# A change to a kernel

A Trainium2 kernel in raw Bass. Each change is traced through the code before it is run; then its result is given, and at the end why.

## The inputs

From the reference program:

~~~python
D_MODEL = 1024
BATCH = 1
SEQ = 1024
DEPTH = 1
HEAD_DIM = 64
MIX_WIDTH = D_MODEL
RWKV_WIDTH = 3 * D_MODEL // 8
LRU_WIDTH = D_MODEL // 4
SBA_WIDTH = MIX_WIDTH - RWKV_WIDTH - LRU_WIDTH
RWKV_HEADS = RWKV_WIDTH // HEAD_DIM
LRU_BLOCKS = LRU_WIDTH // HEAD_DIM
SBA_HEADS = SBA_WIDTH // HEAD_DIM
DECAY_RANK = 64
ICLR_RANK = 64
GATE_RANK = 128
RWKV_GN_EPS = 64e-5
CONV_WIDTH = 4
LRU_C = 8.0
SBA_BLOCK = 128
RWKV_COLS = 3 * RWKV_WIDTH + DECAY_RANK + ICLR_RANK + GATE_RANK
LRU_COLS = 2 * LRU_WIDTH
SBA_COLS = 3 * SBA_WIDTH
IN_COLS = RWKV_COLS + LRU_COLS + SBA_COLS
N_EXPERTS = 16
N_GROUPS = 4
EXPERTS_PER_GROUP = N_EXPERTS // N_GROUPS
TOP_K = 2
D_EXPERT = 512
MOE_BLOCK = 256
ALPHA = (2.0 * DEPTH) ** 0.25
BETA = (8.0 * DEPTH) ** -0.25
LN_EPS = 1e-5
RMS_EPS = 1e-6
kernel_name = 'hymba_rwkv7_rglru_stickbreak_grouped_moe'
~~~

The reference program's inputs, by name, type and shape:

~~~text
x: float32 [1, 1024, 1024]
w_in: float32 [1, 1024, 3072]
shift_mu: float32 [1, 1408]
rwkv_w0: float32 [1, 384]
rwkv_w_up: float32 [1, 64, 384]
rwkv_a0: float32 [1, 384]
rwkv_a_up: float32 [1, 64, 384]
rwkv_g_up: float32 [1, 128, 384]
rwkv_k_k: float32 [1, 384]
rwkv_k_a: float32 [1, 384]
rwkv_r_k: float32 [1, 384]
rwkv_ln_g: float32 [1, 384]
rwkv_ln_b: float32 [1, 384]
lru_conv_w: float32 [1, 4, 256]
lru_conv_b: float32 [1, 256]
lru_wa: float32 [1, 4, 64, 64]
lru_ba: float32 [1, 256]
lru_wx: float32 [1, 4, 64, 64]
lru_bx: float32 [1, 256]
lru_lambda: float32 [1, 256]
lru_norm_g: float32 [1, 256]
sba_norm_g: float32 [1, 384]
w_out: float32 [1, 1024, 1024]
ln1_g: float32 [1, 1024]
ln1_b: float32 [1, 1024]
ln2_g: float32 [1, 1024]
ln2_b: float32 [1, 1024]
router_w: float32 [1024, 16]
router_b: float32 [16]
exp_w_gate: float32 [1, 16, 1024, 512]
exp_w_up: float32 [1, 16, 1024, 512]
exp_w_down: float32 [1, 16, 512, 1024]
~~~

## The kernel

This version passes the check below. Parts that the changes do not touch are left out, as marked.

~~~python
import math
from contextlib import ExitStack
import concourse.bass as bass
from concourse import mybir
F32 = mybir.dt.float32
BF16 = mybir.dt.bfloat16
I32 = mybir.dt.int32
U32 = mybir.dt.uint32
U8 = mybir.dt.uint8
ALU = mybir.AluOpType
ACT = mybir.ActivationFunctionType
AX = mybir.AxisListType
D = 1024
S = 1024
P = 128
NT = S // P
KT = D // P
# ... lines 18 to 27 left out
HB = 512
E_N, E_G, G_E, E_F = 16, 4, 4, 512
FT = E_F // P
ALPHA = 2.0 ** 0.25
# ... lines 32 to 35 left out
TURN = [g * G_E + j for j in range(G_E) for g in range(E_G)]
MAXR = 32
EARLY = 7
SLOTS = 10
def wait(e, sem, v):
    if v > 0:
        e.wait_ge(sem, v)
def layer_kernel(nc, t, out):
    ctx = ExitStack()
    with ctx:
# ... lines 46 to 70 left out
        TT = sb("TT", [P, 3, S])
        SQ = sb("SQ", [P, 9, S])
        YT = sb("YT", [P, KT, S])
# ... lines 74 to 91 left out
        PS = [ctx.enter_context(nc.psum_tensor(f"PS{i}", [P, 2 * HB], F32)) for i in range(4)]
# ... lines 93 to 108 left out
        s_pq, s_pk, s_pz, s_pm = [sem(f"delta_{x}_in_psum") for x in ("products", "rows", "z", "level")]
# ... lines 110 to 118 left out
        s_n1d, s_n1a = sem("norm1_dve"), sem("norm1_act")
        s_lgp, s_lga, s_lgw = sem("logit_parts_in_psum"), sem("logit_parts_copied_act"), sem("folded_weights_dve")
        s_wt, s_xq, s_eg = sem("w_outT_loaded"), sem("xT_loaded_again"), sem("two_experts_chosen")
        s_rtw, s_csp, s_csd = sem("router_weights_scaled"), sem("router_sums_in_psum"), sem("router_consts_dve")
        s_lgt, s_lgd = sem("logit_shift"), sem("logits_done")
        s_rpool, s_q, s_qd, s_qa, s_qp = [sem(f"router_{x}") for x in ("pool", "chain", "dve", "act", "pe")]
        s_tab = sem("block_table_ready")
        s_gh, s_gp, s_gates = sem("gate_one_hots"), sem("gates_in_psum"), sem("block_gates_ready")
        s_acc, s_put, s_gc = sem("sums_initialized"), sem("scatter_tokens_picked"), sem("block_gate_picked")
        s_hot, s_idp, s_idx, s_x1d = [sem(x) for x in ("dispatch_one_hots", "tokens_in_psum", "block_tokens", "x1_stored")]
        s_pick = sem("block_tokens_picked")
        s_third = [*s_w, *[sem(f"weight_thirds_loaded{k}") for k in range(4, 6)], *s_xr[2:6]]
        s_xg, s_xgp, s_ta, s_td = sem("block_rows"), sem("block_transposed"), sem("xgT_act"), sem("xgT_dve")
        s_g1, s_u1, s_si, s_hd = sem("gate_in_psum"), sem("up_in_psum"), sem("silu_done"), sem("hidden_done")
        s_htp, s_htd, s_y1 = sem("hidden_transposed"), sem("hiddenT_copied"), sem("down_in_psum")
        s_hd2, s_htp2, s_hta = sem("hidden_done_2"), sem("hidden_transposed_2"), sem("hiddenT_copied_2_act")
# ... lines 135 to 228 left out
        def pair_act(e, p, after):
            n, r = FIRST_PAIR + 2 * p, FIRST_PAIR + 2 * p - LRU_T
            A, B = pair_rows(p)
            wait(e, s_mp, 5 * p + 1)
            wait(e, s_pd, r)
            e.copy(A[:, 0:HB], quarter(p, 0)).then_inc(s_me, 1)
# ... lines 235 to 241 left out
        def pair_dve(e, p, after):
            n, r = FIRST_PAIR + 2 * p, FIRST_PAIR + 2 * p - LRU_T
            A, B = pair_rows(p)
# ... lines 245 to 317 left out
        def proj_act(e, n):
            wait(e, s_pp, n + 1)
            if n < LRU_T:
                e.copy(YT[:, 3 + n, :], PS[n % 2][:, :]).then_inc(s_pe, 1)
# ... lines 322 to 327 left out
            elif n < CT:
                e.copy(SQ[:, n - RW_END, :], PS[n % 2][:, :]).then_inc(s_pe, 1)
            else:
                e.copy(SV[:, n - CT, :], PS[n % 2][:, 0:SBA_W]).then_inc(s_pe, 1)
# ... lines 332 to 340 left out
        def lru_dve(e, u):
            A, B, Cc, Dd, G, X = lru_bufs(u)
            n = [0]
            def step(ins):
                ins.then_inc(s_ld[u], 1)
                n[0] += 1
                return n[0]
# ... lines 348 to 387 left out
        def lru_act(e, u, part):
            A, B, Cc, Dd, G, X = lru_bufs(u)
# ... lines 390 to 422 left out
            e.activation(X, B, ACT.Ln, scale=2.0).then_inc(s_la, 1)
# ... lines 424 to 434 left out
        def lru_pe(e, u, part):
            A, B = lru_bufs(u)[0:2]
# ... lines 437 to 497 left out
            def step(ins):
                ins.then_inc(s_rd, 1)
                n[0] += 1
# ... lines 501 to 562 left out
        def masks_pool(e):
# ... lines 564 to 566 left out
            e.iota(jf, [[1, P]], base=0, channel_multiplier=0).then_inc(s_iota, 1)
# ... lines 568 to 570 left out
            e.affine_select(out=begin[:, :], in_=begin[:, :], compare_op=ALU.not_equal, fill=1.0, base=HB - P,
                            pattern=[[-1, HB]], channel_multiplier=1).then_inc(s_masks, 1)
# ... lines 573 to 577 left out
            def step(ins):
                ins.then_inc(s_own, 1)
                n[0] += 1
                e.wait_ge(s_own, n[0])
# ... lines 582 to 655 left out
        def mats_pool(e):
# ... lines 657 to 663 left out
            for b in range(NB):
                tk, _ = tile_of(b)
# ... lines 666 to 689 left out
        def keep_clock(e, bank, n):
            for _ in range(n):
                e.matmul(bank, identb[:, :], restart[:, 0:bank.shape[1]], start=True, stop=True)
# ... lines 693 to 728 left out
        def state_dve(e, b, c):
            j = 2 * b + c
            _, ck = tile_of(b)
# ... lines 732 to 736 left out
        def mats_pe(e, b):
# ... lines 738 to 760 left out
            def rows(g, bank):
                for k, src in enumerate((KS[:, g, :] if g < 2 else KB[:, g, tk], RW[:, 6 + g, tk], BKC[:, 0, g, :], BKC[:, 1, g, :])):
                    ins = e.transpose(RB(bank)[:, k * P:(k + 1) * P], src, ident[:, :])
                ins.then_inc(s_pk, 1)
# ... lines 765 to 831 left out
        def mats_act(e, b):
            yield
            def rows(g, bank):
                wait(e, s_pk, 3 * b + g + 1)
                e.copy(BUF[:, g, KK:KKC + 1, :], RB(bank).rearrange("p (k c) -> p k c", k=4)).then_inc(s_tok, 1)
            def level(lv):
                wait(e, s_pm, b * NM1 + lv)
                e.copy(blocks(M1), spread(PS[2 + lv % 2])).then_inc(s_m1, 1)
# ... lines 840 to 857 left out
            e.copy(JG[:, :, :], PS[3][:, :].rearrange("p (c x) -> p c x", c=2)[:, :, 0:2 * GC]).then_inc(s_wy, 1)
            yield
            wait(e, s_pj, b + 1)
            e.copy(JG[:, :, :], PS[3][:, :].rearrange("p (c x) -> p c x", c=2)[:, :, 0:2 * GC]).then_inc(s_jg, 1)
# ... lines 862 to 1018 left out
        def sba_turned(e, u, hh):
            if 0 <= u < NU:
# ... lines 1021 to 1023 left out
                e.copy(AT2[u % 2][:, hh, 0:w], PS[1][:, 0:w]).then_inc(s_bt, 1)
# ... lines 1025 to 1140 left out
        parts = TT[:, 1, :]
        RX = RW[:, 8:11, :].rearrange("p a b -> p (a b)")
        roff = [0]
        def small(n):
            a = roff[0]
            roff[0] += n
            return RX[:, a:a + n]
        ones, onesb, beforeb = small(P), small(P // 2).bitcast(BF16), small(P // 2).bitcast(BF16)
        rt_w = small(KT * E_N)
        rt_b = small(E_N)
        rt_bias, rt_sums, rt_const = small(KT * E_N), small(2 * E_N), small(2 * E_N)
        stats, mv = small(2 * 12).rearrange("p (b c) -> p b c", b=2), small((NT + 2) * 4).rearrange("p (b c) -> p b c", b=NT + 2)
        gate = small(2 * NT).rearrange("p (k i) -> p k i", k=2)
        gate_rest = small(2 * NT)
# ... lines 1155 to 1161 stand in the diff
        cur_tok, put_tok = small(1).bitcast(U32), small(1).bitcast(U32)
        cur_gate = small(1)
        last_tok, last_at = small(2), small(2)
        last_rows = small(2).bitcast(U32)
        rev4 = small(G_E)
        earlier, rank_of = small(G_E * G_E), small(2 * G_E)
        NORM_D, NORM_A = 6, 3
        def over(x, n):
            return x.rearrange("p (m o) -> p m o", o=1).broadcast_to([P, x.shape[1], n])
        def under(x, n):
            return x.rearrange("p (o m) -> p o m", o=1).broadcast_to([P, n, x.shape[1]])
        def out_residual(e, i):
# ... lines 1174 to 1179 left out
            e.scalar_tensor_tensor(x, x, ALPHA, PS[i % 2][:, :], ALU.mult, ALU.add).then_inc(s_n1d, 1)
            wait(e, s_n1d, d0 + 1)
            for half in range(2):
                ins = e.bn_stats(st[:, 6 * half:6 * half + 6], x[:, half * HB:(half + 1) * HB])
            ins.then_inc(s_n1d, 1)
            wait(e, s_n1d, d0 + 2)
            e.bn_aggr(m[:, 0:2], st).then_inc(s_n1d, 1)
        def out_shift(e, i):
            m = mv[:, i, :]
            wait(e, s_n1d, NORM_D * i + 3)
            wait(e, s_n1a, NORM_A * i + 2)
            e.scalar_tensor_tensor(m[:, 3:4], m[:, 0:1], -1.0, m[:, 2:3], ALU.mult, ALU.mult).then_inc(s_n1d, 1)
        def out_gain(e, i):
# ... lines 1193 to 1195 left out
            e.tensor_tensor(x1, x1, LN1[0], ALU.mult).then_inc(s_n1d, 1)
        def out_bias(e, i):
            x1 = X1[:, i, :]
            wait(e, s_n1d, NORM_D * i + 5)
            e.tensor_tensor(x1, x1, LN1[1], ALU.add).then_inc(s_n1d, 1)
# ... lines 1201 to 1205 left out
        def out_root_act(e, i):
            m, d0, a0 = mv[:, i, :], NORM_D * i, NORM_A * i
            wait(e, s_n1d, d0 + 3)
# ... lines 1209 to 1211 left out
        def out_norm_act(e, i):
            m, d0, a0 = mv[:, i, :], NORM_D * i, NORM_A * i
            wait(e, s_n1d, d0 + 4)
            wait(e, s_n1a, a0 + 2)
            e.activation(X1[:, i, :], XR[i % 6], ACT.Identity, scale=m[:, 2:3], bias=m[:, 3:4]).then_inc(s_n1a, 1)
        def store_x1(e, i):
            wait(e, s_n1d, NORM_D * (i + 1))
# ... lines 1219 to 1222 left out
        def mixed_sp(e):
# ... lines 1224 to 1232 left out
            for k in range(2):
                e.dma_start(LN1[k], t["ln"][k:k + 1, :].broadcast_to([P, D])).then_inc(s_rc, 16)
# ... lines 1235 to 1244 left out
            e.dma_start(rt_b, t["router_b"].broadcast_to([P, E_N])).then_inc(s_rc, 16)
# ... lines 1246 to 1253 left out
            wait(e, s_lgp, 1)
# ... lines 1255 to 1257 left out
            wait(e, s_lgp, 3)
            for n in range(3):
                load_third(e, n)
        OUT_KT = [3, 4, 5, 6, 7, 0, 1, 2]
        def out_pe(e, i, halves=range(2), kts=OUT_KT):
            for half in halves:
                for kt in kts:
                    if i == 0 and half == 0 and kt == OUT_KT[0]:
                        wait(e, s_ba, BA * NU)
                        wait(e, s_na, 2 * NPAIR - 3)
                        wait(e, s_wo, 16 * 4)
                    if i == 0 and half == 0 and kt == 5:
                        wait(e, s_nd, NPAIR - 1)
                    if i == 0 and half == 0 and kt == 7:
                        wait(e, s_nd, NPAIR)
                        wait(e, s_wo2, 16 * 4)
                    if i == 1 and half == 0 and kt == OUT_KT[0]:
                        wait(e, s_na, 2 * NPAIR)
                    if i >= 2 and half == 0 and kt == OUT_KT[0]:
                        wait(e, s_n1d, NORM_D * (i - 2) + 1)
                    if kt == 0:
                        wait(e, s_f4d, NPAIR if i < NT // 2 else 2 * NPAIR)
                    ins = e.matmul(PS[i % 2][:, half * HB:(half + 1) * HB], YT[:, kt, i * P:(i + 1) * P],
                                   WO[kt][:, half * HB:(half + 1) * HB], start=kt == OUT_KT[0], stop=kt == OUT_KT[-1])
                if kts[-1] == OUT_KT[-1] and half == 1:
                    ins.then_inc(s_op, 1)
        def after_delta_pe(e):
# ... lines 1285 to 1310 left out
            out_pe(e, 4, [0])
            merge_folded_pe(e)
            out_pe(e, 4, [1])
            logit_parts_pe(e)
            out_pe(e, 5, [0])
            merge_logits_pe(e)
            out_pe(e, 5, [1])
            out_pe(e, 6)
# ... lines 1319 to 1326 stand in the diff
            rnorm_root(e, 0)
            rnorm_root(e, 1)
# ... lines 1329 to 1331 left out
            for k in range(2):
                e.mul(LN1[k], LN1[k], ALPHA).then_inc(s_scaled, 1)
# ... lines 1334 to 1355 left out
        def after_delta_dve(e):
# ... lines 1357 to 1388 left out
            for i in range(5, NT - 1):
                out_residual(e, i)
                out_shift(e, i)
                logits_dve(e, i)
                out_gain(e, i)
# ... lines 1394 to 1401 stand in the diff
        def fold_pe(e):
            wait(e, s_lgw, 1)
            wait(e, s_wt, 16 * KT)
            for half in range(2):
                cols = slice(half * HB, (half + 1) * HB)
                for j in range(2):
                    for q in range(4):
                        ins = e.matmul(PS[2][U * q:U * (q + 1), cols], rt_w32[:, 2 * q + j, :], WOT[2 * q + j][:, cols],
                                       start=j == 0, stop=j == 1)
            ins.then_inc(s_lgp, 1)
        def merge_folded_pe(e):
# ... lines 1413 to 1416 left out
            ins.then_inc(s_lgp, 1)
        def logit_parts_pe(e):
            wait(e, s_lgw, 2)
            wait(e, s_xq, 16 * KT)
            for half in range(2):
                cols = slice(half * HB, (half + 1) * HB)
# ... lines 1423 to 1427 left out
            ins.then_inc(s_lgp, 1)
        def merge_logits_pe(e):
# ... lines 1430 to 1433 left out
            ins.then_inc(s_lgp, 1)
        def copy_parts_act(e, k):
            wait(e, s_lgp, 2 * k + 1)
            e.copy(parts, PS[2][:, :]).then_inc(s_lga, 1)
        def folded_dve(e):
            wait(e, s_lgp, 2)
            e.tensor_scalar_mul(folded, by_quarter(PS[3][:, 0:KT * U]), 1.0 / ALPHA).then_inc(s_lgw, 1)
        def raw_logits_dve(e):
            wait(e, s_lgp, 4)
            step(e, e.tensor_copy(te(pm), by_quarter(PS[3][:, HB:HB + NT * U])[:, :, 0:E_N]))
        def router_weights_dve(e):
            by_kt = lambda x: x.rearrange("p (k e) -> p k e", e=E_N)
            wait(e, s_rc, 16 * 4)
            e.tensor_tensor(by_kt(rt_bias), by_kt(rt_w), over(vec[:, V_L1B:V_L1B + KT], E_N), ALU.mult).then_inc(s_rtw, 1)
            e.wait_ge(s_rtw, 1)
            e.tensor_tensor(by_kt(rt_w), by_kt(rt_w), over(vec[:, V_L1G:V_L1G + KT], E_N), ALU.mult).then_inc(s_rtw, 1)
# ... lines 1450 to 1453 left out
            wait(e, s_rpool, 1)
# ... lines 1455 to 1459 left out
        def router_consts_pe(e):
            wait(e, s_rpool, 1)
# ... lines 1462 to 1469 left out
        def logits_dve(e, i):
            m, l = mv[:, i, :], lg[:, i * E_N:(i + 1) * E_N]
            wait(e, s_csd, 2)
            wait(e, s_n1d, NORM_D * i + 4)
# ... lines 1474 to 1478 left out
        am = small(NT * E_N // 2).bitcast(BF16)
        hi, lo = [small(2 * NT * E_G) for _ in range(2)]
        cand, rank4, either = [small(NT * G_E) for _ in range(3)]
        oh4, top = small(2 * NT * G_E), small(2 * NT * G_E)
        oh12, k16_2 = small(2 * NT * E_N), small(2 * NT * E_N)
        oh1, oh2, k16 = oh12[:, 0:NT * E_N], oh12[:, NT * E_N:], k16_2[:, 0:NT * E_N]
        q1, q2, q3, g4 = [small(NT * E_G) for _ in range(4)]
        c8 = [small(NT) for _ in range(3)]
        zero, tail, whole, left, left_sum, whole_sum, n_own, packed, of_expert = [small(E_N) for _ in range(9)]
        n_int, units, quads, thirds_i, extra = [small(E_N).bitcast(I32) for _ in range(5)]
# ... lines 1489 to 1495 stand in the diff
        in_col = YT[:, 1, 2 * NT * NCOL:3 * NT * NCOL].bitcast(BF16).rearrange("p (k c) -> p k c", c=NCOL)
        at = lambda k: YT[:, 1, 3 * NT * NCOL + 2 * NT * k:3 * NT * NCOL + 2 * NT * (k + 1)]
        at_pos, at_own, at_lag, at_first, at_96, at_row96, at_over, at_units = [at(k).bitcast(I32) for k in range(8)]
        at_past, at_fixed, at_roam, at_diff, at_base = [at(k) for k in range(8, 13)]
        gate_hot = YT[:, 2, 0:3 * NT * NCOL].bitcast(BF16).rearrange("p (k v c) -> p k v c", v=3, c=NCOL)
        gate_bf = YT[:, 2, 3 * NT * NCOL:3 * NT * NCOL + 3 * NT].bitcast(BF16).rearrange("p (v k) -> p v k", v=3)
# ... lines 1502 to 1508 stand in the diff
        in_rounds, gates_in = PS[1][:, HB:HB + 2 * NCOL], PS[2][:, 6 * P:6 * P + 3 * NCOL]
        assert roff[0] <= 3 * S
        def te(x):
            return x.rearrange("p (i e) -> p i e", e=E_N)
        def router_pool(e):
# ... lines 1514 to 1523 left out
            e.memset(least[:, 1:], 1.0)
            e.iota(rank_of, [[1, 2], [1, G_E]], base=1 - G_E, channel_multiplier=0, allow_small_or_imprecise_dtypes=True)
# ... lines 1526 to 1532 stand in the diff
                .then_inc(s_rpool, 1)
            e.wait_ge(s_rpool, 1)
            e.affine_select(out=earlier, in_=earlier, compare_op=ALU.is_gt, fill=0.0, base=0,
                            pattern=[[-1, G_E], [1, G_E]], channel_multiplier=0)
            e.affine_select(out=beforeb, in_=onesb, compare_op=ALU.is_gt, fill=0.0, base=0,
                            pattern=[[1, P]], channel_multiplier=-1).then_inc(s_rpool, 1)
        steps = [0]
        def go(ins):
            ins.then_inc(s_q, 1)
            steps[0] += 1
        def step(e, ins):
            go(ins)
            e.wait_ge(s_q, steps[0])
        def quad(x):
            return x.rearrange("p (q e) -> p q e", e=G_E)
        def choose(e, a, b, turn):
            n = b - a
            TTo, RED = e.tensor_tensor, e.tensor_reduce
# ... lines 1551 to 1557 stand in the diff
            TTo(te(lg_), te(lg_), over(top1, E_N), ALU.subtract).then_inc(s_qd, 1)
            if turn == 3:
                out_gain(e, NT - 1)
            e.wait_ge(s_qa, turn)
            duo = lambda x: x.rearrange("p (q h) -> p q h", h=2)
            go(TTo(duo(hi_), quad(pr_)[:, :, 0::2], quad(pr_)[:, :, 1::2], ALU.max))
            step(e, TTo(duo(lo_), quad(pr_)[:, :, 0::2], quad(pr_)[:, :, 1::2], ALU.min))
            go(TTo(over(q1_, 1), duo(hi_)[:, :, 0:1], duo(hi_)[:, :, 1:2], ALU.max))
# ... lines 1566 to 1574 left out
            square = lambda x: x.rearrange("p (i a b) -> p i a b", a=G_E, b=G_E)
            turned = lambda x: x.rearrange("p (i a b) -> p i b a", a=G_E, b=G_E)
            rows = lambda x: x.rearrange("p (i a o) -> p i a o", a=G_E, o=1).broadcast_to([P, n, G_E, G_E])
            cols = lambda x: x.rearrange("p (i o b) -> p i o b", o=1, b=G_E).broadcast_to([P, n, G_E, G_E])
# ... lines 1579 to 1581 left out
            step(e, TTo(te(k16_), te(k16_), under(earlier, n), ALU.mult))
            step(e, TTo(square(pm_), square(k16_), turned(k16_), ALU.subtract))
            step(e, RED(quad(rank_), turned(pm_), AX.X, ALU.add))
            both4 = lambda x: x.rearrange("p (k i b) -> p k i b", k=2, b=G_E)[:, :, a:b, :]
            twice4 = lambda x: x.rearrange("p (o i b) -> p o i b", o=1, b=G_E).broadcast_to([P, 2, n, G_E])
            step(e, TTo(both4(oh4), twice4(rank_),
                        rank_of.rearrange("p (k o b) -> p k o b", k=2, o=1).broadcast_to([P, 2, n, G_E]), ALU.is_equal))
            ohs = [of(oh4[:, k * NT * G_E:(k + 1) * NT * G_E]) for k in range(2)]
# ... lines 1590 to 1614 stand in the diff
            then(e.tensor_copy(early_of[:, :, 2], early_gate))
            then(TTo(early_gate, early_gate, early_of[:, :, 2], ALU.subtract))
            then(e.tensor_copy(early_of[:, :, 3], early_gate))
            then(TTo(early_gate, early_gate, early_of[:, :, 3], ALU.subtract))
# ... lines 1619 to 1630 stand in the diff
            step(e, e.tensor_scalar(empty[:, 0:1], place_f[:, 0:1], 0.0, row_trash, ALU.is_equal, ALU.mult))
            step(e, e.scalar_tensor_tensor(place_f[:, 0:1], early_sum[:, 1:2], float(P), place_f[:, 0:1], ALU.mult, ALU.add))
            e.scalar_tensor_tensor(block_tok[:, 0:1], place_f[:, 0:1], -1.0, empty[:, 0:1], ALU.add, ALU.add)\
# ... lines 1634 to 1642 stand in the diff
            step(e, TTo(picked, picked, under(early_not, 2), ALU.mult))
            ahead(e, s_hd, s_hd2, s_yd, s_htd)
        def router_dve(e):
# ... lines 1646 to 1652 stand in the diff
            step(e, e.tensor_single_scalar(quads, n_int, 7, ALU.logical_shift_right))
            step(e, TTo(whole, quads, least, ALU.max))
            step(e, e.scalar_tensor_tensor(left, whole, -4.0, units, ALU.mult, ALU.add))
            step(e, e.tensor_scalar_max(left, left, 0.0))
            go(e.tensor_tensor_scan(whole_sum, whole, zero, 1.0, ALU.add, ALU.add))
            step(e, e.tensor_tensor_scan(left_sum, left, zero, 0.0, ALU.add, ALU.add))
            step(e, e.scalar_tensor_tensor(thirds_i, left_sum, 43.0, tail, ALU.mult, ALU.add))
            step(e, e.tensor_single_scalar(extra, thirds_i, 7, ALU.logical_shift_right))
            go(e.scalar_tensor_tensor(lag[:, 1:], extra, -3.0, left_sum, ALU.mult, ALU.add))
            step(e, TTo(r_end[:, 1:], whole_sum, extra, ALU.add))
            step(e, TTo(n_own, r_end[:, 1:], r_end[:, 0:E_N], ALU.subtract))
            step(e, e.scalar_tensor_tensor(packed, lag[:, 0:E_N], 32.0, n_own, ALU.mult, ALU.add))
# ... lines 1665 to 1671 stand in the diff
            oh, k2 = oh12, k16_2
            step(e, TTo(both(k2), both(oh), twice(lg), ALU.mult))
            step(e, RED(place, te(k2), AX.X, ALU.add))
            step(e, e.tensor_copy(place_i, place))
            step(e, e.tensor_single_scalar(at_pos, place_i, 12, ALU.logical_shift_right))
            go(e.tensor_scalar(at_own, place_i, 5, 31, ALU.logical_shift_right, ALU.bitwise_and))
            step(e, e.tensor_scalar_mul(at_96, at_pos, 683.0))
            go(e.scalar_tensor_tensor(at_past, at_own, -3.0 * U, at_pos, ALU.mult, ALU.add))
            step(e, e.tensor_single_scalar(at_row96, at_96, 16, ALU.logical_shift_right))
            go(e.tensor_scalar_max(at_over, at_past, 0.0))
            step(e, e.scalar_tensor_tensor(at_fixed, at_row96, float(U), at_pos, ALU.mult, ALU.add))
            go(e.tensor_single_scalar(at_units, at_over, 5, ALU.logical_shift_right))
            step(e, e.tensor_scalar(at_lag, place_i, 10, 3, ALU.logical_shift_right, ALU.bitwise_and))
            step(e, e.scalar_tensor_tensor(at_roam, at_units, 3.0 * U, at_over, ALU.mult, ALU.add))
            go(e.tensor_single_scalar(at_first, place_i, 31, ALU.bitwise_and))
            step(e, e.scalar_tensor_tensor(at_roam, at_lag, float(P), at_roam, ALU.mult, ALU.add))
            go(e.scalar_tensor_tensor(at_base, at_first, float(P), at_roam, ALU.mult, ALU.add))
# ... lines 1689 to 1706 stand in the diff
            step(e, e.tensor_scalar(empty[:, 1:], place_f[:, 1:], 0.0, row_trash, ALU.is_equal, ALU.mult))
            step(e, e.scalar_tensor_tensor(place_f[:, 1:], tiles, float(P), place_f[:, 1:], ALU.mult, ALU.add))
            e.scalar_tensor_tensor(block_tok[:, 1:], place_f[:, 1:], -1.0, empty[:, 1:], ALU.add, ALU.add).then_inc(s_idx, 1)
        def gates_dve(e):
            TTo = e.tensor_tensor
            both_gates = gate.rearrange("p k i -> p (k i)")
# ... lines 1713 to 1720 left out
        def block_gates_dve(e):
# ... lines 1722 to 1725 left out
            TTo(rest, rest, gates_in[:, 2 * NCOL + 1:3 * NCOL], ALU.add).then_inc(s_gates, 1)
        def router_act(e, turn):
            a, b = ((0, 5), (5, EARLY), (EARLY, NT))[turn - 1]
            e.wait_ge(s_qd, (1, 3, 6)[turn - 1])
            e.activation(pr[:, a * E_N:b * E_N], lg[:, a * E_N:b * E_N], ACT.Exp).then_inc(s_qa, 1)
        def early_places_pe(e):
            e.wait_ge(s_qd, 4)
            picks = te(am)[:, 0:EARLY, TURN[0]]
            e.matmul(early_place, beforeb, picks, start=True, stop=False)
            for i in range(1, EARLY):
# ... lines 1736 to 1745 stand in the diff
            e.wait_ge(s_qd, 7)
            for i in range(NT):
                ins = e.matmul(counts, onesb, am[:, i * E_N:(i + 1) * E_N], start=i == 0, stop=i == NT - 1)
            ins.then_inc(s_qp, 1)
            e.matmul(places, beforeb, am, start=True, stop=False)
            for i in range(1, NT):
                ins = e.matmul(places[:, i * E_N:NT * E_N], onesb, am[:, 0:(NT - i) * E_N], start=False, stop=i == NT - 1)
            ins.then_inc(s_qp, 1)
        def tokens_pe(e):
            for n in range(2 * NT):
                if n % NT == 0:
                    e.wait_ge(s_hot, n // NT + 1)
# ... lines 1758 to 1769 left out
        HOLD = [AT_XS, AT_XS + 4, AT_XS + 8, AT_SQ, AT_SQ + 4, AT_RW, AT_RW + 4, AT_KB, AT_KB + 4, AT_SQ + 8]
# ... lines 1771 to 1775 left out
        Xg, XgT, Yb = YT[:, 5, :], YT[:, 6, :], YT[:, 4, :]
        Sg, Hh, HhT = YT[:, 7, 0:HB], YT[:, 7, HB:2 * HB], YT[:, 3, 0:HB]
        def load_third(e, n):
            j, at = n % 3, HOLD[n % SLOTS] * S
            w, width = t[("w_gate", "w_upx", "w_down")[j]], (E_F, E_F, D)[j]
            e.dma_start(ALL[:, at:at + 4 * S].rearrange("p (a f) -> p a f", f=width),
                        w[TURN[n // 3]].rearrange("(a p) f -> p a f", p=P)).then_inc(s_third[n % SLOTS], 16)
# ... lines 1783 to 1789 left out
        def ahead(e, *sems):
            for x in sems:
                e.sem_inc(x)
        def moe_sp(e):
            for i in range(4, NT - 1):
# ... lines 1795 to 1808 stand in the diff
            wait(e, s_tab, 1)
            e.wait_ge(s_y1, table(e, T_END + 1, MAXR, 1) + 1)
            e.sem_inc(s_tick[0])
            load_third(e, SLOTS - 1)
            def released(n):
                r = table(e, T_USED + n // 3 + 1, MAXR + 2, 1)
                if n % 3 == 2:
                    e.wait_ge(s_y1, r + 1)
# ... lines 1817 to 1823 left out
            for k in range(2):
                e.dma_start(LN2[k], t["ln"][2 + k:3 + k, :].broadcast_to([P, D])).then_inc(s_l2, 16)
# ... lines 1826 to 1832 left out
        def sums_pool(e):
            wait(e, s_n1d, NORM_D)
            e.dma_start(sums[S:ROWS, :], X1[:, 0, :]).then_inc(s_ys, 16)
        def moe_pool(e):
            e.wait_ge(s_idx, 1)
            e.wait_ge(s_x1d, 16 * NT)
# ... lines 1839 to 1851 stand in the diff
                e.indirect_dma_start(Xg, None, x1d, bass.IndirectOffsetOnAxis(cur_tok, 0)).then_inc(s_xg, 16)
            def scatter(i):
# ... lines 1854 to 1880 left out
                e.indirect_dma_start(out[0], bass.IndirectOffsetOnAxis(last_rows[:, k:k + 1], 0), FIN[NT + k], None)\
                 .then_inc(s_ug, 16)
# ... lines 1883 to 1890 stand in the diff
            here, one, two = [HOLD[(n - back) % SLOTS] * S for back in (0, 3, 6)]
            start = here + behind[0] * (one - here) + (behind[1] * (two - one) if len(behind) > 1 else 0)
            places = (here, one, two)[:1 + len(behind)]
            return nc.s_assert_within(start, min(places), max(places),
                                      skip_runtime_bounds_check_because="a sum of steps from slot to slot")
        def four_blocks(e, acc, rows, at, slots, start, stop):
            roam, here = slots
            for q in range(4):
                r = slice(U * q, U * (q + 1))
                base = (here if q else roam) + at
# ... lines 1901 to 1903 left out
        def gate_products(e, slots, kts=range(KT)):
            for kt in kts:
                ins = four_blocks(e, PS[0][:, 0:HB], XgT[:, kt * P:(kt + 1) * P], kt * E_F, slots, kt == 0, kt == KT - 1)
            if kt == KT - 1:
                ins.then_inc(s_g1, 1)
        def up_products(e, slots, kts=range(KT)):
            for kt in kts:
                ins = four_blocks(e, PS[0][:, HB:2 * HB], XgT[:, kt * P:(kt + 1) * P], kt * E_F, slots, kt == 0,
                                  kt == KT - 1)
            if kt == KT - 1:
                ins.then_inc(s_u1, 1)
        def hidden_transposes(e, i, half):
            if half == 0:
# ... lines 1917 to 1920 left out
                ins.then_inc(s_htp, 1)
            else:
                e.wait_ge(s_hd2, i + 2)
                e.wait_ge(s_hta, i + 1)
                for f in range(2, FT):
# ... lines 1926 to 1953 stand in the diff
                e.wait_ge(s_ya, i + 1)
# ... lines 1955 to 1970 stand in the diff
            with e.register("rounds_of_first_expert") as end:
                first_expert_pe(e, end)
            def body(i, expert, behind):
                n = 3 * expert
                slots = [(slot_of(e, n + j, behind), HOLD[(n + j) % SLOTS] * S) for j in range(3)]
                e.wait_ge(s_third[n % SLOTS], third_loaded(n))
                e.wait_ge(s_ta, i + 1)
                e.wait_ge(s_td, i + 1)
                e.wait_ge(s_hd2, i + 1)
# ... lines 1980 to 1982 left out
                e.wait_ge(s_xg, 16 * (i + 2))
# ... lines 1984 to 2007 left out
                e.matmul(last_sums[:, half * HB:(half + 1) * HB], same, LAST_Y[:, half * HB:(half + 1) * HB],
                         start=True, stop=True).then_inc(s_samep, 1)
# ... lines 2010 to 2017 stand in the diff
                e.wait_ge(s_hd2, i + 1)
                e.activation(Sg, PS[0][:, 0:HB], ACT.Silu, scale=1.0 / ALPHA).then_inc(s_si, 1)
            def hidden_turned(i):
                e.wait_ge(s_htp2, i + 2)
# ... lines 2022 to 2028 stand in the diff
                e.wait_ge(s_gc, i + 1)
                e.activation(y[:, 0:HB], PS[3][:, 0:HB], ACT.Copy, scale=cur_gate).then_inc(s_ya, 1)
# ... lines 2031 to 2062 left out
        def moe_dve(e):
            def hidden(i):
                e.wait_ge(s_u1, i + 1)
                e.wait_ge(s_si, i + 1)
                e.wait_ge(s_htp2, i + 1)
                for f, done in ((0, s_hd), (2, s_hd2)):
                    e.tensor_tensor(Hh[:, f * P:(f + 2) * P], Sg[:, f * P:(f + 2) * P],
                                    PS[0][:, HB + f * P:HB + (f + 2) * P], ALU.mult).then_inc(done, 1)
            def hidden_turned(i):
                e.wait_ge(s_htp, i + 2)
# ... lines 2073 to 2079 stand in the diff
                e.wait_ge(s_yd, i + 1)
                e.tensor_copy(cur_gate, block_gate[:, bass.ds(i, 1)]).then_inc(s_gc, 1)
            def gated(i, y):
                e.wait_ge(s_gc, i + 1)
# ... lines 2084 to 2090 stand in the diff
            block_gates_dve(e)
            e.wait_ge(s_ys, 16)
            gated(0, Yb)
# ... lines 2094 to 2097 left out
            e.scalar_tensor_tensor(last_at, last_tok, float(S), last_tok, ALU.is_lt, ALU.mult).then_inc(s_same, 1)
# ... lines 2099 to 2118 left out
            e.tensor_scalar(same, toks_across, last_tok[:, 1:2], None, ALU.is_equal).then_inc(s_same, 1)
# ... lines 2120 to 2146 left out
        def last_rows_dve(e):
            x = FIN[NT + 1]
            wait(e, s_ug, 32)
            for half in range(2):
                cols = slice(half * HB, (half + 1) * HB)
                wait(e, s_samep, 2 + half)
                e.tensor_tensor(x[:, cols], x[:, cols], last_sums[:, cols], ALU.add).then_inc(s_same, 1)
# ... lines 2154 to 2203 left out
        def _(e):
# ... lines 2205 to 2209 left out
        def _(e):
            masks_pool(e)
            for p in range(PAIRS):
                weight_sums(e, p)
# ... lines 2214 to 2220 stand in the diff
                    12: [(lru_pe, 1, 2)]}
        ACT_AFTER = {4: [(lru_act, 0, 0)], 5: [(lru_act, 0, 1)], 6: [(lru_act, 0, 2)], 7: [(lru_act, 1, 0)],
                     9: [(lru_act, 1, 1)], 12: [(lru_act, 1, 2)], RW_END - 1: [(rw_pre_act,)]}
# ... lines 2224 to 2230 left out
        def _(e):
# ... lines 2232 to 2246 left out
        def _(e):
# ... lines 2248 to 2265 left out
        def _(e):
# ... lines 2267 to 2320 left out
~~~

## The check

Each version is built for the chip and then run in the instruction-level simulator with its race detector on. The run must end, and the outputs must be finite and agree with the reference within bounds. A version can fail by a data race, a semaphore race, a deadlock, NaN or inf, wrong values, a read of memory that it has not written, or a refusal by the build. The simulator fills memory that was never written with NaN and refuses most reads of bytes that still belong to an earlier tile.

## Change 1, to the kernel above

~~~diff
--- before.py
+++ after.py
@@ -1155,7 +1155,7 @@
         tab = small(64).bitcast(I32)
         T_END, T_USED, T_REST = 0, E_N + 1, 2 * E_N + 2
         NCOL = MAXR + 1
-        col_iota, row_iota = small(NCOL).bitcast(I32), small(P).bitcast(I32)
+        col_iota, row_iota = small(NCOL).bitcast(I32), small(P // 2).bitcast(BF16)
         tile_no, row_one, row_trash = small(2 * NT), small(1), small(1)
         block_tok = small(NCOL).bitcast(U32)
         block_gate = small(NCOL)
@@ -1319,8 +1319,9 @@
             out_pe(e, 7, [0])
             out_pe(e, 7, [1], OUT_KT[:6])
             early_places_pe(e)
-            out_pe(e, 7, [1], OUT_KT[6:])
+            out_pe(e, 7, [1], OUT_KT[6:7])
             early_tokens_pe(e)
+            out_pe(e, 7, [1], OUT_KT[7:])
         def after_delta_act(e):
             rnorm_square(e, 0)
             rnorm_square(e, 1)
@@ -1394,8 +1395,9 @@
                 out_bias(e, i)
             choose(e, 5, EARLY, 2)
             early_rows_dve(e)
+            early_tokens_dve(e)
             out_residual(e, NT - 1)
-            early_tokens_dve(e)
+            gates_of_chosen(e, 0, EARLY).then_inc(s_eg, 1)
             out_shift(e, NT - 1)
             logits_dve(e, NT - 1)
             early_masks_dve(e)
@@ -1489,7 +1491,8 @@
         edges, lag = small(2 * E_N + 3), small(E_N + 1)
         r_end, r_used = edges[:, 0:E_N + 1], edges[:, E_N + 1:2 * E_N + 2]
         place, place_f, empty = small(2 * NT), small(NCOL), small(NCOL)
-        place_i, place_b, place_r = [small(2 * NT).bitcast(I32) for _ in range(3)]
+        place_i, place_b = [small(2 * NT).bitcast(I32) for _ in range(2)]
+        place_rf = small(2 * NT)
         least = small(E_N)
         row_hot = YT[:, 0, :].bitcast(BF16)
         col_hot = YT[:, 1, 0:2 * NT * NCOL].bitcast(BF16).rearrange("p (k v c) -> p k v c", v=2, c=NCOL)
@@ -1502,7 +1505,7 @@
         early_hot = YT[:, 0, 0:EARLY * P // 2].bitcast(BF16)
         early_of = YT[:, 0, EARLY * P // 2:EARLY * P // 2 + 5 * EARLY // 2 + 1].bitcast(BF16)[:, 0:5 * EARLY]\
             .rearrange("p (i v) -> p i v", v=5)
-        early_at, early_far, early_not = place_i[:, 0:EARLY], place[:, 0:EARLY], place[:, NT:NT + EARLY]
+        early_at, early_far, early_not = place_rf[:, 0:EARLY], place[:, 0:EARLY], place[:, NT:NT + EARLY]
         early_gate, early_gate2 = gate_rest[:, 0:EARLY], gate_rest[:, NT:NT + EARLY]
         early_place, early_sum = PS[3][:, 2 * P:2 * P + EARLY], PS[3][:, 2 * P + NT:2 * P + NT + 5]
         counts, places = PS[1][:, 2 * HB - E_N:2 * HB], PS[1][:, 0:P]
@@ -1526,7 +1529,7 @@
             e.memset(zero, 0.0)
             e.iota(rev4, [[-1, G_E]], base=G_E, channel_multiplier=0, allow_small_or_imprecise_dtypes=True)
             e.iota(col_iota, [[1, NCOL]], base=0, channel_multiplier=0)
-            e.iota(row_iota, [[1, P]], base=0, channel_multiplier=0)
+            e.iota(row_iota, [[1, P]], base=0, channel_multiplier=0, allow_small_or_imprecise_dtypes=True)
             e.iota(tile_no, [[0, 2], [1, NT]], base=0, channel_multiplier=0, allow_small_or_imprecise_dtypes=True)
             e.iota(row_one, [[0, 1]], base=1, channel_multiplier=1, allow_small_or_imprecise_dtypes=True)
             e.iota(row_trash, [[0, 1]], base=S + 1, channel_multiplier=1, allow_small_or_imprecise_dtypes=True)\
@@ -1551,7 +1554,7 @@
             of = lambda x: x[:, a * x.shape[1] // NT:b * x.shape[1] // NT]
             lg_, pr_, pm_, k16_, am_, hi_, lo_ = [of(x) for x in (lg, pr, pm, k16, am, hi[:, 0:2 * NT * E_G], lo)]
             q1_, q2_, q3_, g4_, cand_, rank_, either_ = [of(x) for x in (q1, q2, q3, g4, cand, rank4, either)]
-            top1, top2, total = [of(x) for x in c8]
+            top1, top2 = [of(x) for x in c8[:2]]
             wait(e, s_lgd, b)
             wait(e, s_rpool, 2)
             step(e, RED(top1, te(lg_), AX.X, ALU.max))
@@ -1590,25 +1593,32 @@
             step(e, TTo(either_, ohs[0], ohs[1], ALU.add))
             TTo(square(am_), rows(g4_), cols(either_), ALU.mult).then_inc(s_qd, 1)
             for oh, of4 in zip((oh1, oh2), ohs):
-                go(TTo(square(of(oh)), rows(g4_), cols(of4), ALU.mult))
-            step(e, TTo(both4(top), both4(oh4), twice4(cand_), ALU.mult))
-            step(e, RED(gate[:, :, a:b], both4(top), AX.X, ALU.add))
-            step(e, TTo(total, gate[:, 0, a:b], gate[:, 1, a:b], ALU.add))
+                ins = TTo(square(of(oh)), rows(g4_), cols(of4), ALU.mult)
+            go(ins)
+        def gates_of_chosen(e, a, b):
+            n = b - a
+            total = c8[2][:, a:b]
+            both4 = lambda x: x.rearrange("p (k i b) -> p k i b", k=2, b=G_E)[:, :, a:b, :]
+            twice4 = cand[:, a * G_E:b * G_E].rearrange("p (o i b) -> p o i b", o=1, b=G_E).broadcast_to([P, 2, n, G_E])
+            step(e, e.tensor_tensor(both4(top), both4(oh4), twice4, ALU.mult))
+            step(e, e.tensor_reduce(gate[:, :, a:b], both4(top), AX.X, ALU.add))
+            step(e, e.tensor_tensor(total, gate[:, 0, a:b], gate[:, 1, a:b], ALU.add))
             step(e, e.reciprocal(total, total))
-            step(e, e.scalar_tensor_tensor(gate[:, :, a:b], gate[:, :, a:b], 1.0 / ALPHA, under(total, 2), ALU.mult,
-                                           ALU.mult))
+            return e.scalar_tensor_tensor(gate[:, :, a:b], gate[:, :, a:b], 1.0 / ALPHA, under(total, 2), ALU.mult, ALU.mult)
         def of_first(x):
             return te(x)[:, 0:EARLY, TURN[0]]
+        def early_numbers_pool(e):
+            wait(e, s_lgp, 3)
+            e.tensor_scalar(early_of[:, :, 0], tile_no[:, 0:EARLY], 0.0, row_one, ALU.mult, ALU.add)
+            e.tensor_copy(early_of[:, :, 1], tile_no[:, 0:EARLY]).then_inc(s_rpool, 1)
         def early_gates_pool(e):
-            done = [2]
+            done = [3]
             def then(ins):
                 ins.then_inc(s_rpool, 1)
                 done[0] += 1
                 e.wait_ge(s_rpool, done[0])
             TTo = e.tensor_tensor
             e.wait_ge(s_eg, 1)
-            e.tensor_scalar(early_of[:, :, 0], tile_no[:, 0:EARLY], 0.0, row_one, ALU.mult, ALU.add)
-            then(e.tensor_copy(early_of[:, :, 1], tile_no[:, 0:EARLY]))
             then(TTo(early_gate, gate[:, 0, 0:EARLY], of_first(oh1), ALU.mult))
             then(TTo(early_gate2, gate[:, 1, 0:EARLY], of_first(oh2), ALU.mult))
             then(TTo(early_gate, early_gate, early_gate2, ALU.add))
@@ -1619,12 +1629,13 @@
             then(e.tensor_copy(early_of[:, :, 4], early_gate))
         def early_rows_dve(e):
             TTo = e.tensor_tensor
-            e.tensor_scalar(early_far, of_first(am), -float(P), float(P), ALU.mult, ALU.add).then_inc(s_eg, 1)
-            e.wait_ge(s_eg, 1)
+            e.wait_ge(s_qd, 4)
+            step(e, e.tensor_scalar(early_far, of_first(am), -float(P), float(P), ALU.mult, ALU.add))
             e.wait_ge(s_qp, 1)
             step(e, TTo(early_at, early_place, early_far, ALU.add))
-            TTo(early_hot.rearrange("p (i c) -> p i c", c=P), under(row_iota, EARLY), over(early_at, P), ALU.is_equal)\
-                .then_inc(s_qd, 1)
+            for i in range(EARLY):
+                ins = e.tensor_scalar(early_hot[:, i * P:(i + 1) * P], row_iota, early_at[:, i:i + 1], None, ALU.is_equal)
+            ins.then_inc(s_qd, 1)
         def early_tokens_dve(e):
             e.wait_ge(s_qp, 2)
             step(e, e.tensor_copy(place_f[:, 0:1], early_sum[:, 0:1]))
@@ -1634,9 +1645,6 @@
                 .then_inc(s_idx, 1)
         def early_masks_dve(e):
             TTo = e.tensor_tensor
-            step(e, e.tensor_copy(block_gate[:, 0:1], early_sum[:, 2:3]))
-            step(e, TTo(block_gate[:, 0:1], block_gate[:, 0:1], early_sum[:, 3:4], ALU.add))
-            TTo(block_gate[:, 0:1], block_gate[:, 0:1], early_sum[:, 4:5], ALU.add).then_inc(s_gates, 1)
             step(e, e.tensor_single_scalar(early_not, early_at, P, ALU.is_ge))
             go(TTo(te(am)[:, 0:EARLY, TURN[0]], te(am)[:, 0:EARLY, TURN[0]], early_not, ALU.mult))
             picked = oh12.rearrange("p (k i e) -> p k i e", k=2, e=E_N)[:, :, 0:EARLY, TURN[0]]
@@ -1646,7 +1654,7 @@
             TTo, RED = e.tensor_tensor, e.tensor_reduce
             choose(e, EARLY, NT, 3)
             out_bias(e, NT - 1)
-            e.wait_ge(s_qp, 3)
+            e.wait_ge(s_qp, 4)
             step(e, e.tensor_scalar_add(n_int.rearrange("p (j g) -> p j g", j=G_E), counts.rearrange("p (g j) -> p j g", j=G_E),
                                      float(U - 1)))
             go(e.tensor_single_scalar(units, n_int, 5, ALU.logical_shift_right))
@@ -1665,7 +1673,7 @@
             in_turn = lambda x: x.rearrange("p (j g) -> p j g", j=G_E)
             step(e, e.scalar_tensor_tensor(of_expert.rearrange("p (g j) -> p j g", j=G_E), in_turn(packed), 32.0,
                                         in_turn(r_end[:, 0:E_N]), ALU.mult, ALU.add))
-            e.wait_ge(s_qp, 4)
+            e.wait_ge(s_qp, 5)
             step(e, e.scalar_tensor_tensor(te(lg), te(places), 4096.0, under(of_expert, NT), ALU.mult, ALU.add))
             both = lambda x: x.rearrange("p (k m) -> p k m", k=2)
             twice = lambda x: x.rearrange("p (o m) -> p o m", o=1).broadcast_to([P, 2, NT * E_N])
@@ -1689,18 +1697,20 @@
             step(e, e.scalar_tensor_tensor(at_diff, at_fixed, float(U), at_roam, ALU.add, ALU.subtract))
             step(e, e.scalar_tensor_tensor(at_diff, at_past, 0.0, at_diff, ALU.is_lt, ALU.mult))
             step(e, TTo(place_i, at_base, at_diff, ALU.add))
-            go(e.tensor_single_scalar(place_b, place_i, 7, ALU.logical_shift_right))
-            step(e, e.tensor_single_scalar(place_r, place_i, P - 1, ALU.bitwise_and))
-            rh = row_hot.rearrange("p (k c) -> p k c", c=P)
+            step(e, e.tensor_single_scalar(place_b, place_i, 7, ALU.logical_shift_right))
+            go(e.scalar_tensor_tensor(place_rf, place_b, -float(P), place_i, ALU.mult, ALU.add))
             step(e, TTo(in_col, under(col_iota, 2 * NT), over(place_b, NCOL), ALU.is_equal))
             e.tensor_scalar_mul(col_hot[:, :, 0, :], in_col, row_one)
             step(e, TTo(col_hot[:, :, 1, :], in_col, over(tile_no, NCOL), ALU.mult))
             for k in range(2):
-                TTo(rh[:, k * NT:(k + 1) * NT, :], under(row_iota, NT), over(place_r[:, k * NT:(k + 1) * NT], P),
-                    ALU.is_equal).then_inc(s_hot, 1)
+                for n in range(k * NT, (k + 1) * NT):
+                    ins = e.tensor_scalar(row_hot[:, n * P:(n + 1) * P], row_iota, place_rf[:, n:n + 1], None, ALU.is_equal)
+                ins.then_inc(s_hot, 1)
             go(TTo(r_used[:, 1:], r_end[:, 1:], lag[:, 1:], ALU.add))
             step(e, e.tensor_scalar_add(edges[:, T_REST:T_REST + 1], r_end[:, E_N:E_N + 1], -2.0))
             e.tensor_copy(tab[:, 0:T_REST + 1], edges).then_inc(s_tab, 1)
+        def block_tokens_dve(e):
+            e.tensor_reduce(block_gate[:, 0:1], early_sum[:, 2:5], AX.X, ALU.add).then_inc(s_gates, 1)
             wait(e, s_idp, 1)
             toks, tiles = in_rounds[:, 1:NCOL], in_rounds[:, NCOL + 1:2 * NCOL]
             step(e, e.tensor_copy(place_f[:, 1:], toks))
@@ -1736,10 +1746,16 @@
                 ins = e.matmul(early_place[:, i:EARLY], onesb, picks[:, 0:EARLY - i], start=False, stop=i == EARLY - 1)
             ins.then_inc(s_qp, 1)
         def early_tokens_pe(e):
-            e.wait_ge(s_rpool, 10 + 1)
+            e.wait_ge(s_rpool, 3)
             e.wait_ge(s_qd, 5)
             for i in range(EARLY):
-                ins = e.matmul(early_sum, early_hot[:, i * P:(i + 1) * P], early_of[:, i, :], start=i == 0,
+                ins = e.matmul(early_sum[:, 0:2], early_hot[:, i * P:(i + 1) * P], early_of[:, i, 0:2], start=i == 0,
+                               stop=i == EARLY - 1)
+            ins.then_inc(s_qp, 1)
+        def early_gates_pe(e):
+            e.wait_ge(s_rpool, 11)
+            for i in range(EARLY):
+                ins = e.matmul(early_sum[:, 2:5], early_hot[:, i * P:(i + 1) * P], early_of[:, i, 2:5], start=i == 0,
                                stop=i == EARLY - 1)
             ins.then_inc(s_qp, 1)
         def places_pe(e):
@@ -1795,14 +1811,14 @@
                 store_x1(e, i)
             wait(e, s_xg, 16)
             wait(e, s_op, NT)
-            for n in (3, 4):
-                load_third(e, n)
+            load_third(e, 3)
             store_x1(e, NT - 1)
+            load_third(e, 4)
             wait(e, s_x1d, 16 * (NT + 1))
             wait(e, s_acc, 16 * NT)
             wait(e, s_ys, 16)
+            wait(e, s_xg, 32)
             load_third(e, 5)
-            wait(e, s_xg, 32)
             wait(e, s_gates, 2)
             for n in range(6, SLOTS - 1):
                 load_third(e, n)
@@ -1839,13 +1855,14 @@
             e.tensor_scalar_min(cur_tok, block_tok[:, 0:1], EARLY * P - 1).then_inc(s_pick, 1)
             e.wait_ge(s_pick, 1)
             e.indirect_dma_start(Xg, None, x1d[0:EARLY * P, :], bass.IndirectOffsetOnAxis(cur_tok, 0)).then_inc(s_xg, 16)
+            early_gates_pool(e)
             wait(e, s_tab, 1)
             e.wait_ge(s_idx, 2)
             e.wait_ge(s_x1d, 16 * (NT + 1))
             rounds = but_two(e)
             e.wait_ge(s_acc, 16 * NT)
             def gather(i):
-                e.wait_ge(s_xgp, i + 1)
+                e.wait_ge(s_xgp, i * 2)
                 e.tensor_copy(cur_tok, block_tok[:, bass.ds(i, 1)]).then_inc(s_pick, 1)
                 e.wait_ge(s_pick, i + 1)
                 e.sem_inc(s_tick[1])
@@ -1883,8 +1900,7 @@
         def xg_transposes(e, half):
             for kt in range(half * KT // 2, (half + 1) * KT // 2):
                 ins = e.transpose(PS[1][:, kt * P:(kt + 1) * P], Xg[:, kt * P:(kt + 1) * P], ident[:, :])
-            if half == 1:
-                ins.then_inc(s_xgp, 1)
+            ins.then_inc(s_xgp, 1)
         def slot_of(e, n, behind):
             if not behind:
                 return HOLD[n % SLOTS] * S
@@ -1926,28 +1942,29 @@
                     ins = e.transpose(PS[2][:, f * P + HB - 2 * P:(f + 1) * P + HB - 2 * P], Hh[:, f * P:(f + 1) * P],
                                       ident[:, :])
                 ins.then_inc(s_htp2, 1)
-        def down_products(e, i, slots, half):
-            for f in range(FT):
+        def down_products(e, i, slots, half, parts=range(FT)):
+            for f in parts:
                 if half == 0 and f == 2:
                     e.wait_ge(s_hta, i + 2)
                 ins = four_blocks(e, PS[3][:, half * HB:(half + 1) * HB], HhT[:, f * P:(f + 1) * P], f * D + half * HB,
                                   slots, f == 0, f == FT - 1)
-            if half == 1:
+            if half == 1 and f == FT - 1:
                 ins.then_inc(s_y1, 1)
         def first_expert_pe(e, end):
             slots = [(HOLD[n] * S,) * 2 for n in range(3)]
             with e.Fori(0, end) as i:
                 e.wait_ge(s_third[0], third_loaded(0))
                 e.wait_ge(s_ta, i + 1)
+                e.wait_ge(s_hd2, i + 1)
+                gate_products(e, slots[0], range(4))
                 e.wait_ge(s_td, i + 1)
-                e.wait_ge(s_hd2, i + 1)
-                gate_products(e, slots[0], range(2))
+                gate_products(e, slots[0], range(4, 5))
+                early_gates_pe(e)
                 places_pe(e)
-                gate_products(e, slots[0], range(2, KT))
+                gate_products(e, slots[0], range(5, KT))
                 e.wait_ge(s_third[1], third_loaded(1))
-                up_products(e, slots[1], range(6))
+                up_products(e, slots[1])
                 tokens_pe(e)
-                up_products(e, slots[1], range(6, KT))
                 hidden_transposes(e, i, 0)
                 hidden_transposes(e, i, 1)
                 e.wait_ge(s_third[2], third_loaded(2))
@@ -1955,16 +1972,17 @@
                 e.wait_ge(s_yd, i + 1)
                 e.wait_ge(s_htd, i + 2)
                 down_products(e, i, slots[2], 0)
+                down_products(e, i, slots[2], 1, range(2))
                 e.wait_ge(s_xg, 16 * (i + 2))
                 for half in range(2):
                     xg_transposes(e, half)
                 gates_pe(e)
                 e.wait_ge(s_tab, 1)
                 e.reg_load(end, tab[0:1, T_END + 1:T_END + 2])
-                down_products(e, i, slots[2], 1)
+                down_products(e, i, slots[2], 1, range(2, FT))
         def moe_pe(e):
-            ahead(e, s_xgp, s_htp, s_htp2, s_y1)
-            keep_clock(e, PS[0][:, 0:HB], 14)
+            ahead(e, s_htp, s_htp2, s_y1)
+            keep_clock(e, PS[0][:, 0:HB], 22)
             e.wait_ge(s_xg, 16)
             for half in range(2):
                 xg_transposes(e, half)
@@ -2010,8 +2028,9 @@
         def moe_act(e):
             ahead(e, s_ya, s_hta)
             router_act(e, 3)
+            e.wait_ge(s_xgp, 1)
+            e.copy(XgT[:, 0:HB], PS[1][:, 0:HB]).then_inc(s_ta, 1)
             e.wait_ge(s_xgp, 2)
-            e.copy(XgT[:, 0:HB], PS[1][:, 0:HB]).then_inc(s_ta, 1)
             e.copy(XgT[:, HB:2 * HB], PS[1][:, HB:2 * HB]).then_inc(s_td, 1)
             def hidden(i):
                 e.wait_ge(s_g1, i + 1)
@@ -2022,7 +2041,7 @@
                 e.wait_ge(s_y1, i + 1)
                 e.copy(HhT[:, 2 * P:4 * P], PS[2][:, HB:HB + 2 * P]).then_inc(s_hta, 1)
             def rows_turned(i):
-                e.wait_ge(s_xgp, i + 3)
+                e.wait_ge(s_xgp, i * 2 + 3)
                 e.copy(XgT[:, 0:HB], PS[1][:, 0:HB]).then_inc(s_ta, 1)
             def gated(i, y):
                 e.wait_ge(s_y1, i + 2)
@@ -2073,7 +2092,7 @@
                 e.wait_ge(s_y1, i + 1)
                 e.tensor_copy(HhT[:, 0:2 * P], PS[2][:, 0:2 * P]).then_inc(s_htd, 1)
             def rows_turned(i):
-                e.wait_ge(s_xgp, i + 3)
+                e.wait_ge(s_xgp, i * 2 + 4)
                 e.tensor_copy(XgT[:, HB:2 * HB], PS[1][:, HB:2 * HB]).then_inc(s_td, 1)
             def gate_of(i):
                 e.wait_ge(s_ya, i + 1)
@@ -2084,7 +2103,9 @@
                 e.wait_ge(s_y1, i + 2)
                 e.tensor_scalar_mul(y[:, HB:2 * HB], PS[3][:, HB:2 * HB], cur_gate).then_inc(s_yd, 1)
             hidden(0)
+            block_tokens_dve(e)
             hidden_turned(0)
+            step(e, gates_of_chosen(e, EARLY, NT))
             gates_dve(e)
             gate_of(0)
             rows_turned(0)
@@ -2214,7 +2235,7 @@
             mats_pool(e)
             router_pool(e)
             sums_pool(e)
-            early_gates_pool(e)
+            early_numbers_pool(e)
             moe_pool(e)
         RW_AT = [RW_END + 2 * g for g in range(NPAIR)]
         PE_AFTER = {4: [(lru_pe, 0, 0), (lru_pe, 0, 1)], 6: [(lru_pe, 0, 2)], 7: [(lru_pe, 1, 0), (lru_pe, 1, 1)],
~~~

### Trace

1. Hunks in order.
- `row_iota` becomes bf16, `small(P // 2)`.
- The last k-step of `out_pe(e, 7, [1])` moves after `early_tokens_pe`.
- DVE tail: `early_tokens_dve` comes before `out_residual`, and `gates_of_chosen(e, 0, EARLY)` increments s_eg.
- `place_r` gives way to the f32 `place_rf`, and `early_at` moves there.
- The gate division is split out of `choose`.
- `early_numbers_pool` is new, and `early_gates_pool` counts from 3.
- The one-hots use a scalar per tile.
- `early_masks_dve` loses three block_gate lines.
- The s_qp waits become 4 and 5. `block_tokens_dve` and `early_gates_pe` are new.
- SP loads are reordered.
- `early_gates_pool` moves inside `moe_pool`, after the first gather.
- s_xgp now rises twice per round. Down products are split, and the PE order in round 0 changes.

2. `row_iota`: 64 f32 words hold 128 bf16, and 0..127 is exact in bf16. `tensor_scalar(early_hot[:, i*P:(i+1)*P], row_iota, early_at[:, i:i+1], None, ALU.is_equal)` has one SBUF tensor and a [P,1] f32 scalar. The Vector engine can read such a scalar. Slices i = 0..6 fill 896 bf16 = 448 words, the size of `early_hot`. `step` waits for `early_at` before the first slice.

3. Space: `row_iota` loses 64 words and `place_rf` replaces `place_r` at equal size, so the total falls.

4. PE split of tile 7. The open group lies in PS[1] columns 512..1023, while early_tokens_pe writes PS[3] columns 264..265. These are different banks, so no has_written bits are shared. Is there a cycle? `early_tokens_pe` needs s_rpool 3 and s_qd 5. DVE reaches `early_rows_dve` before `out_residual(7)`, so it does not need s_op 8. No cycle.

5. s_rpool: `router_pool` gives 2 and `early_numbers_pool` 3. The `then` calls are three gate products and sums (4, 5, 6), copy (7), subtract (8), copy (9), subtract (10), copy (11). `early_gates_pe` waits for 11, which agrees. `early_of` is YT[:,0] words 448..465, in the columns of token tile 3. `wait(e, s_lgp, 3)` comes from PE after `out_pe(e, 4, ...)`, so tile 3's reads are over.

6. s_qd: two from each of choose 1 and choose 2 gives 4, `early_hot` 5, choose 3 gives 6 and 7. The waits in `router_act` (1, 3, 6), in `early_tokens_pe` (5) and for the counts (7) agree. s_qp: early places 1, tokens 2, gates 3, counts 4, places 5, matching `wait_ge(s_qp, 4)` and 5.

7. `early_gates_pe` writes early_sum columns 2:5 with a start that clears the bank's bits but not its data. Could DVE still be reading columns 0 and 1? PE waits for s_rpool 11. Pool gets there only after `e.wait_ge(s_idx, 1)`, which the last instruction of `early_tokens_dve` raises. The DVE reads are therefore over.

8. The block_gate lines left `early_masks_dve`, so what ordering left with them? Formerly, DVE passed `wait_ge(s_qp, 2)` before the masks. That increment came from an `early_tokens_pe` that waited for s_rpool 11, so every Pool read of the one-hots preceded the masks. Now `early_tokens_pe` waits only for s_rpool 3, the tile and row numbers.

9. The bytes: Pool executes `then(TTo(early_gate, gate[:, 0, 0:EARLY], of_first(oh1), ALU.mult))` and the same with oh2. `of_first` is `te(x)[:, 0:EARLY, TURN[0]]` with TURN[0] = 0, so it reads oh12 elements 0, 16, ..., 96 and 128, 144, ..., 224. DVE executes `TTo(picked, picked, under(early_not, 2), ALU.mult)`, where `picked` is `oh12...[:, :, 0:EARLY, TURN[0]]`: the same 14 elements, written.

10. Does anything order them? Pool's side waits for s_eg 1 (before the masks), s_idx 1 (before the masks), s_x1d 16*NT and s_pick 1. None of these holds DVE. DVE, after raising s_eg, runs `out_shift` (s_n1d 45, s_n1a 23), `logits_dve` (s_csd 2, s_n1d 46), then the masks with only `step` waits on its own s_q. The ACT work behind s_n1a waits for s_n1d, not for Pool. Lines 1474 to 1478 inside `logits_dve` are left out and unchanged; the printed waits contain no Pool progress past 3. The first DVE wait that depends on s_rpool 11 is s_qp 4 in `router_dve`, after the masks. No path makes Pool's reads finish before DVE writes, and none makes DVE write first.

11. Which wins? Pool first waits for stored tiles and issues an indirect gather, then does its products. DVE has a few small operations. DVE may well win. `early_not` is 0 for each token that the early block takes, so the gates of block 0 would then become 0: wrong numbers as well. Either way the conflict is an unordered read against a write.

12. Are other moved accesses ordered? `row_hot` covers all of YT[:,0], including `early_hot` and `early_of`. DVE writes it after s_qp 4 and 5, which follow `early_gates_pe` on PE, so those matmuls are over. The block_gate reduce reads early_sum columns 2:5 after s_qp 5. `down_products` half 0 overwrites PS[3] only after `wait_ge(s_htd, 2)`, and `hidden_turned(0)` follows `block_tokens_dve` on DVE.

13. s_xgp: with the `ahead` gone, rounds give 2, 4, 6. Gather 1 waits for 2, gather 2 for 4. ACT `rows_turned(0)` waits for 3 and DVE for 4. The halves lie in different banks of PS[1], so ACT reading half 0 while PE writes half 1 does not collide. Gate products 0..3 read XgT columns 0..511 after s_ta; product 4 follows s_td.

14. Deadlock in round 0: DVE `hidden(0)` needs s_u1, raised by `up_products` before `tokens_pe`. `block_tokens_dve` needs s_idp, raised before the hidden transposes. The transposes' s_hd is met by `hidden(0)`. SP's `wait(e, s_xg, 32)` precedes load 5, and round 0 uses only thirds 0 to 2. Nothing circular appears.

15. Late gates: `step(e, gates_of_chosen(e, EARLY, NT))` runs before `gates_dve` and reads cand and oh4 of tile 7; no printed line in `router_dve` writes them.

16. Weighing: the counters, banks and shapes agree. The one fault is the Pool read of oh1/oh2 against the DVE mask write of oh12, which no semaphore orders on any schedule. Wrong gates for block 0 are a possible consequence, ranked below. The forecast is that the race detector reports this pair first.

Verdict before the run: it fails with a data race (chance of passing: 5 in 100).

### Result

The version failed with a data race.

~~~text
PsumBankConflict: PSUM bank conflict (core 0): PE WRITE(PS1) and the earlier DVE READ(PS1) both use PSUM bank 2, partitions 0-31, and nothing orders them: the earlier instruction is DVE instruction #710 and engine PE is only synchronized with DVE instructions through #709.
Prior Instruction I-3978 : DVE TensorScalarPtr wait:S[x_rows_loaded1]>=32 out=[dt.float32@RK_set+15360:[[17408, 128], [1, 1024]]] in=[dt.float32@RK_set+15360:[[17408, 128], [1, 1024]], 1.189207115002721, dt.float32@PS1_set:[[1024, 128], [1, 1024]]] op0=AluOpType.mult reverse0=False op1=AluOpType.add reverse1=False apply_transpose=False is_tensor_scalar_addr=False is_scalar_tensor_tensor=True is_tensor_tensor_scan=False negate_second_output=False  update:S[norm1_dve]++1
Current Instruction I-9082 :  PE Matmult wait:S[block_rows]>=16 out=[dt.float32@PS1_set:[[1024, 128], [1, 128]]] in=[dt.float32@ident_set:[[128, 128], [1, 128]], dt.float32@YT_set+5120:[[8192, 128], [1, 128]]] start_tensor_calc=True stop_tensor_calc=True is_transpose=True tile_size=(128, 128) tile_position=(0, 0) 
~~~

## Trying a fix

PE's first transpose in `xg_transposes`, waiting only for block_rows >= 16, writes PS1 while nothing orders it after DVE #710, `out_residual(e, 7)`, which reads PS[7 % 2]. PE is ordered only through #709. Moving `early_tokens_dve` ahead of `out_residual(e, NT - 1)` did this: s_idx 1 releases the gather, and the gather releases PE, before that read. PE can wait for the read's own count, `NORM_D * (NT - 1) + 1`, 43; restoring the old order would undo the early gather. Separately, steps 8 to 11 found Pool's `of_first(oh1)` and `of_first(oh2)` reads unordered against the `picked` write. That write has to follow Pool's count 11. `router_dve` already gets this through s_qp, so the masking belongs there, before `oh12` is used.

~~~diff
--- before.py
+++ after.py
@@ -1647,7 +1647,5 @@
             TTo = e.tensor_tensor
             step(e, e.tensor_single_scalar(early_not, early_at, P, ALU.is_ge))
-            go(TTo(te(am)[:, 0:EARLY, TURN[0]], te(am)[:, 0:EARLY, TURN[0]], early_not, ALU.mult))
-            picked = oh12.rearrange("p (k i e) -> p k i e", k=2, e=E_N)[:, :, 0:EARLY, TURN[0]]
-            step(e, TTo(picked, picked, under(early_not, 2), ALU.mult))
+            step(e, TTo(te(am)[:, 0:EARLY, TURN[0]], te(am)[:, 0:EARLY, TURN[0]], early_not, ALU.mult))
             ahead(e, s_hd, s_hd2, s_yd, s_htd)
         def router_dve(e):
@@ -1679,4 +1677,6 @@
             twice = lambda x: x.rearrange("p (o m) -> p o m", o=1).broadcast_to([P, 2, NT * E_N])
             oh, k2 = oh12, k16_2
+            picked = oh12.rearrange("p (k i e) -> p k i e", k=2, e=E_N)[:, :, 0:EARLY, TURN[0]]
+            step(e, TTo(picked, picked, under(early_not, 2), ALU.mult))
             step(e, TTo(both(k2), both(oh), twice(lg), ALU.mult))
             step(e, RED(place, te(k2), AX.X, ALU.add))
@@ -1984,4 +1984,5 @@
             ahead(e, s_htp, s_htp2, s_y1)
             keep_clock(e, PS[0][:, 0:HB], 22)
+            e.wait_ge(s_n1d, NORM_D * (NT - 1) + 1)
             e.wait_ge(s_xg, 16)
             for half in range(2):
~~~

Count 43 is raised by the conflicting read itself, and that read needs only s_op 8, which PE raises before `moe_pe`, so no cycle arises. The moved masking follows s_qp 5, hence s_rpool 11 and all Pool products; `early_not` survives in `place` until the later reduction. Neither edit needs more space, and `step` keeps its count. The remaining risk is a hidden fault, such as a left-out use of the doubled s_xgp count. Chance of passing: 77 in 100.

The patched version passed the check.

The run confirms that the patched version passes; it was not run on a chip. The PE wait cures the reported conflict. The masking move also orders the second pair, but no run tested it alone. The gather stays released ahead of `out_residual(e, NT - 1)`; masking `oh12` before the third `choose` is given up, while `am` is still masked there.

"has to follow Pool's count 11" is false: counts 4 and 5 are the two reads, so 5 suffices. "needs only s_op 8" is false: the read also waits for x_rows_loaded1 >= 32. The read's wait for s_op and the loads behind x_rows_loaded1 stand in left-out lines, so that no cycle arises rests on the run, which ended. "would undo the early gather" is false: the kernel before the change has that gather too, and the old order only releases it after the residual.

## Why change 1 failed

The rule is that engines must be ordered per PSUM bank and quadrant, and a wait covers only the instruction that released it and what is ordered before that one. Before the change the residual preceded `early_tokens_dve`, so the gather's chain covered it. `keep_clock` with 22 matmuls waits for no DVE instruction, so it orders nothing here.

By the Trainium skill's page on PSUM, a TensorE write that overlaps a VectorE read in one bank and quadrant raises PSUM_COLLISION, and the reader mostly gets wrong data. A chip would thus meet the fault whenever the two overlap; were the transposes to come first, the residual would read their data in place of the projection. Whether the gather's latency usually hides it was not run.

For the second pair the rule is that a write must follow another engine's earlier reads of the same bytes. Before the change, s_qp 2 carried that order.

The trace in hindsight. The outcome was reached by another pair: steps 8 to 11 decided it on Pool's reads of oh1/oh2 against the DVE write of `picked`. The message does not name that pair, so step 16's forecast that the race detector reports it first is false.

The printed code supports that second race, though no run reported it. The patched version does not have it: `picked` is written in `router_dve` after `e.wait_ge(s_qp, 5)`, which follows Pool's count 11 through PE.

Step 16 is false: "The one fault is the Pool read of oh1/oh2". PS[1] was unordered as well, so its "banks ... agree" fails on bank 2. Step 13 checked PS[1] only between PE and the copies, and never asked who last read it before the first transposes.

Step 15's "no printed line in `router_dve` writes them" is false as written: its call `choose(e, EARLY, NT, 3)` writes oh4 of tile 7, which is what the late gates need. No printed line after that call writes it.

Step 10 leaned in part on left-out lines of `logits_dve`. The result leaves step 11's zero gates open.

To carry over. When an instruction that starts a semaphore chain is moved ahead of another access on its own engine, check every instruction released by the chain that conflicts with that access, which in PSUM includes any access by another engine to the same bank and quadrant. The chain no longer covers the access, so some other order must.
